# A change to a kernel

A Trainium2 kernel in Tile for eight cores. Each change is traced through the code before it is run; then its result is given, and at the end why.

## The inputs

From the reference program:

~~~python
D_MODEL = 1024
BATCH = 1
SEQ = 256
DEPTH = 2
HG_HEADS = 8
HG_DK = 128
HG_DV = 128
HG_WIDTH = HG_HEADS * HG_DK
HG_CHUNK = 64
ATT_Q_HEADS = 16
ATT_KV_HEADS = 4
ATT_GROUP = ATT_Q_HEADS // ATT_KV_HEADS
ATT_HEAD_DIM = 64
ATT_WIDTH = ATT_Q_HEADS * ATT_HEAD_DIM
ATT_KV_WIDTH = ATT_KV_HEADS * ATT_HEAD_DIM
WINDOW = 128
ATT_BLOCK = 128
ROPE_THETA = 500000.0
ROPE_DIM = ATT_HEAD_DIM // 4
FFN_HIDDEN = ((8 * D_MODEL // 3 + 255) // 256) * 256
EPS = 1e-6
MIN_F = 1e-30
IN_SIZES = (HG_WIDTH, HG_WIDTH, HG_WIDTH, HG_WIDTH, ATT_WIDTH, ATT_KV_WIDTH, ATT_KV_WIDTH, D_MODEL, D_MODEL)
IN_COLS = 4 * HG_WIDTH + ATT_WIDTH + 2 * ATT_KV_WIDTH + 2 * D_MODEL
kernel_name = "hgrn2_swa_sink_gated_hybrid"
_drawn_inputs = setup_float32
def setup_float32(seed: int = 0) -> dict:
    key = jax.random.key(0)
    ks = jax.random.split(key, 16)
    f32 = jnp.float32
    nrm = lambda k, shape, scale: jax.random.normal(k, shape, f32) * scale
    return {
        "x": nrm(ks[0], (BATCH, SEQ, D_MODEL), 1.0),
        "norm1": 1.0 + nrm(ks[1], (DEPTH, D_MODEL), 0.01),
        "w_in": nrm(ks[2], (DEPTH, D_MODEL, IN_COLS), D_MODEL ** -0.5),
        "lb_logits": nrm(ks[3], (DEPTH, HG_WIDTH), 0.5),
        "hg_norm": 1.0 + nrm(ks[4], (DEPTH, HG_WIDTH), 0.01),
        "attn_sinks": nrm(ks[5], (DEPTH, ATT_Q_HEADS), 0.5),
        "w_pa": nrm(ks[6], (DEPTH, HG_WIDTH, D_MODEL), HG_WIDTH ** -0.5),
        "w_pb": nrm(ks[7], (DEPTH, ATT_WIDTH, D_MODEL), ATT_WIDTH ** -0.5),
        "w_o": nrm(ks[8], (DEPTH, D_MODEL, D_MODEL), D_MODEL ** -0.5),
        "norm2": 1.0 + nrm(ks[9], (DEPTH, D_MODEL), 0.01),
        "w_gate": nrm(ks[10], (DEPTH, D_MODEL, FFN_HIDDEN), D_MODEL ** -0.5),
        "w_up": nrm(ks[11], (DEPTH, D_MODEL, FFN_HIDDEN), D_MODEL ** -0.5),
        "w_down": nrm(ks[12], (DEPTH, FFN_HIDDEN, D_MODEL), FFN_HIDDEN ** -0.5),
        "final_norm": 1.0 + nrm(ks[13], (D_MODEL,), 0.01),
    }
def setup_float32(seed=0):
    import zlib
    import numpy as np
    out = dict(_drawn_inputs(seed))
    spreads = {}
    factors = {'norm1': 7.145,
     'lb_logits': 3.563,
     'hg_norm': 8.0,
     'attn_sinks': 6.415,
     'norm2': 5.518,
     'final_norm': 5.487}
    for name, (base, spread) in spreads.items():
        noise = np.random.default_rng([zlib.crc32(name.encode()), seed]).standard_normal(out[name].shape)
        drawn = base * np.exp(spread * noise) if base else spread * noise
        out[name] = __import__('jax').numpy.asarray(drawn.astype(out[name].dtype))
    for name, factor in factors.items():
        out[name] = (out[name] * factor).astype(out[name].dtype)
    return out
def setup_inputs():
    return {k: jnp.asarray(v).astype(jnp.bfloat16) for k, v in setup_float32(0).items()}
~~~

## The kernel

This version passes the check below. Parts that the changes do not touch are left out, as marked.

~~~python
import math
import numpy as np
import ml_dtypes
from concourse import mybir
import concourse.bass as bass
ALU = mybir.AluOpType
ACT = mybir.ActivationFunctionType
AX = mybir.AxisListType
BF = mybir.dt.bfloat16
F32 = mybir.dt.float32
GROUP = [list(range(8))]
LN2 = math.log(2.0)
EPS = 1e-6
ZMIN = -69.07755279
PAT = "R p f -> S p R f"
HOP, PEHOP = 0.13, 0.24
LEAD = 8.0
def is_ap(x):
    return hasattr(x, "tensor") and hasattr(x, "ap") and hasattr(x, "offset")
def spans(ap):
    dims = [(int(a), int(b)) for a, b in ap.ap]
    ps = max(1, dims[0][0])
    lo = int(ap.offset) % ps if len(dims) > 1 else int(ap.offset)
    free = sorted((a, b) for a, b in dims[1:] if a and b > 1)
    ext, i = 1, 0
    while i < len(free) and (free[i][0] <= ext or i == 0):
        ext += free[i][0] * (free[i][1] - 1)
        i += 1
    starts = [lo]
    for a, b in free[i:]:
        starts = [x + a * j for x in starts for j in range(b)]
    return [(ap.tensor.name, x, x + ext) for x in starts]
def nfree(ap):
    n = 1
    for x in ap.shape[1:]:
        n *= int(x)
    return n
class Op:
    __slots__ = ("eng", "name", "run", "outs", "ins", "dur", "lat", "preds", "succs", "prio", "start", "end", "idx",
                 "tiles", "fixed", "bonus", "rdy")
class Recorder:
    def __init__(self, nc):
        self.nc, self.ops, self.tag_of, self.cap = nc, [], {}, {}
        self.psum = set()
        self.bonus = 0.0
    def tile(self, pool, space, shape, dt, name, tag=None, bufs=None, default=1):
        tag = tag or name
        t = pool.tile(shape, dt, name=name, tag=tag, bufs=bufs or default)
        nm = t[:].tensor.name
        self.tag_of[nm] = (space, tag)
        self.cap[(space, tag)] = bufs or default
        if space == "ps":
            self.psum.add(nm)
        return t
    def add(self, eng, name, run, outs, ins, dur, lat, fixed=None):
        o = Op()
        o.eng, o.name, o.run, o.dur, o.lat, o.fixed = eng, name, run, dur, lat, fixed
        o.outs, o.ins = [x for a in outs for x in spans(a)], [x for a in ins for x in spans(a)]
        o.idx = len(self.ops)
        o.bonus = self.bonus
        self.ops.append(o)
        return o
    def engine(self, eng, obj):
        rec = self
        class Proxy:
            def __getattr__(self, meth):
                def call(*a, **k):
                    outs = []
                    ins = []
                    args = list(a)
                    if "out" in k:
                        outs.append(k["out"])
                    else:
                        outs.append(args[0])
                        args = args[1:]
                    if k.get("accum_out") is not None:
                        outs.append(k["accum_out"])
                    ins += [x for x in args if is_ap(x)]
                    ins += [v for q, v in k.items() if q not in ("out", "accum_out") and is_ap(v)]
                    dur, lat = rec.cost(eng, meth, outs, ins, a, k)
                    rec.add(eng, meth, lambda: getattr(obj, meth)(*a, **k), outs, ins, dur, lat)
                return call
        return Proxy()
    def cost(self, eng, meth, outs, ins, a, k):
        ps = any(x.tensor.name in self.psum for x in ins)
        two = all("float32" not in str(x.dtype) for x in outs + ins)
        big = [x for x in ins if nfree(x) > 1 or nfree(outs[0]) == 1]
        n = max([nfree(x) for x in ins + outs])
        ptr = sum(1 for x in ins if nfree(x) == 1) if n > 1 else 0
        if eng == "PE":
            cols = int(k["rhs"].size() // k["rhs"].shape[0]) if False else (
                nfree(k["rhs"]) if meth == "matmul" else int(ins[0].shape[0]))
            return max(cols, 32) * 0.00047, PEHOP
        if eng == "ACT":
            acc = 0.093 if k.get("accum_out") is not None else 0
            return (0.051 if ps else 0.093) + n * 0.000833 + 0.093 * ptr + acc, HOP
        if eng == "DVE":
            if meth == "memset":
                return 0.07, HOP
            if meth == "reciprocal":
                return 0.08, HOP
            rate = 0.00104
            if meth in ("tensor_copy", "tensor_scalar"):
                if not ps:
                    rate /= 4 if two else 2
                elif two:
                    rate /= 2
            elif meth == "tensor_tensor" and two and not ps:
                rate /= 2
            return 0.068 + n * rate + 0.06 * ptr, HOP
        if eng == "POOL":
            return 0.1 + n * (0.0009 if meth == "tensor_copy" else 0.002), HOP
        return 0.1, HOP
    def schedule(self):
        ops = self.ops
        last_w, readers, last_pe = {}, {}, {}
        for o in ops:
            o.preds, o.succs = {}, []
            o.tiles = {n for n, _, _ in o.outs + o.ins if n in self.tag_of}
            def dep(p, lat):
                if p is not o:
                    o.preds[p.idx] = max(o.preds.get(p.idx, 0), lat)
            if o.eng == "PE":
                n = o.outs[0][0]
                if n in last_pe:
# ... lines 126 to 157 left out
        eng_free, left = {}, {o.idx: len(o.preds) for o in ops}
        ready_t = {o.idx: 0.0 for o in ops}
        cand = [o for o in ops if not left[o.idx]]
        done, tend = [], {}
        while cand:
            best = None
            ests = []
            for o in cand:
                t = max(ready_t[o.idx], eng_free.get(o.eng, 0.0))
                if o.fixed is not None:
                    t = o.fixed
                ok = True
                need = {}
                for n in o.tiles:
# ... lines 172 to 174 left out
                for tg, c in need.items():
                    fr = sorted(free_at[tg])
                    if len(fr) < c:
                        ok = False
                        break
                    t = max(t, fr[c - 1])
                if ok:
                    ests.append((t, o))
            assert ests, "slots: " + str([(o.name, [self.tag_of[n] for n in o.tiles if n not in held]) for o in cand][:9])
            tmin, o0 = min(ests, key=lambda e: (e[0], -e[1].prio))
            t, o = max(((t, o) for t, o in ests if o.eng == o0.eng and t <= tmin + 0.12), key=lambda e: e[1].prio)
            o.start, o.end = t, t + o.dur
            o.rdy = ready_t[o.idx]
            if o.fixed is None:
                eng_free[o.eng] = o.end
            cand.remove(o)
            done.append(o)
            for n in o.tiles:
                if n not in held:
                    held[n] = True
                    fr = free_at[self.tag_of[n]]
                    fr.remove(min(fr))
                users[n] -= 1
                tend[n] = max(tend.get(n, 0.0), o.end + HOP)
                if users[n] == 0:
                    free_at[self.tag_of[n]].append(tend[n])
            for s_ in o.succs:
                ready_t[s_.idx] = max(ready_t[s_.idx], o.end + s_.preds[o.idx])
                left[s_.idx] -= 1
                if not left[s_.idx]:
                    cand.append(s_)
        assert len(done) == len(ops)
        done.sort(key=lambda o: (o.start, o.idx))
        return done
def input_shard_spec():
    A = ("core_a", "core_b", "hbm")
    return {
        "w_pa": (None, None, A), "w_pb": (None, None, A), "w_o": (None, None, A),
        "w_gate": (None, None, A), "w_up": (None, None, A), "w_down": (None, A, None),
        "lb_logits": (None, A), "hg_norm": (None, A), "attn_sinks": (None, A),
        "norm2": (None, A), "final_norm": (A,),
    }
def bf(a):
    return np.ascontiguousarray(a).astype(ml_dtypes.bfloat16)
def const_tables():
    u = np.arange(128)[:, None]
    t = np.arange(128)[None, :]
    M = np.zeros((128, 9, 128), np.float32)
# ... lines 223 to 230 left out
    NEG = -1e30
    mbB = np.concatenate([np.where(t > u, 0.0, NEG), np.where(t <= u, 0.0, NEG)], 1)
    cb = np.concatenate([np.eye(128), M.reshape(128, -1), mask.reshape(128, -1),
                         mbB], 1)
    inv = 500000.0 ** (-np.arange(8) * 2.0 / 16)
# ... lines 236 to 240 left out
    rope = np.concatenate(tabs, 1).astype(np.float32)
    return bf(cb), rope
def kernel(tc, ins, outs):
    nc = tc.nc
    V, S, T, G = nc.vector, nc.scalar, nc.tensor, nc.gpsimd
    out = outs[0]
    cb_np, rope_np = const_tables()
    cb_d = nc.inline_tensor(cb_np)
    rope_d = nc.inline_tensor(rope_np)
    with tc.sbuf_pool(name="sb", bufs=1) as P, tc.sbuf_pool(name="wk", bufs=2) as W, \
            tc.psum_pool(name="ps", bufs=7) as PP:
        R = Recorder(nc)
        WP = W
        class W:
            @staticmethod
            def tile(shape, dt, name, tag=None, bufs=2):
                return R.tile(WP, "sb", shape, dt, name, tag, bufs)
        def bank(dt=F32, n=512):
            return R.tile(PP, "ps", [128, n], dt, "bk", "bk", 7)
        S.preload_act_table_set("natural_log_exp_and_others")
        EN = {"n": [], "t": 1.3}
        def arrive(dst, slow=1):
            n = int(dst.shape[0]) * nfree(dst) * 2
            EN["t"] += n * slow / 350e3
            R.add("LD", "load", lambda: None, [dst], [], 0.0, 0.0, fixed=EN["t"] + 2.0)
        def wload(dst, src, depth=None, slow=1):
            i = nc.sync.dma_start(out=dst, in_=src)
            arrive(dst, slow)
            if depth and len(EN["n"]) >= depth:
                tc.add_manual_dep(i.ins, EN["n"][-depth].ins.name, mybir.DependencyInfo(
                    mybir.DependencyClass.Sync, mybir.DependencyReason.DATA), reason="pace")
            EN["n"].append(i)
            return i
        xtok = [P.tile([128, 1024], BF, name=f"xtok{h}") for h in range(2)]
        ncb = cb_np.shape[1]
        cb = P.tile([128, ncb], BF, name="cb")
        gat = P.tile([32, 128], BF, name="gat")
        gat2 = P.tile([32, 128], BF, name="gat2")
        gat3 = P.tile([1, 128], BF, name="gat3")
        win = [P.tile([128, 8, 1024], BF, name=f"win{l}") for l in range(2)]
        xo = P.tile([128, 2, 128], BF, name="xo")
        lbr = P.tile([2, 128], BF, name="lbr")
        skr = P.tile([1, 4], BF, name="skr")
        fnr = P.tile([1, 128], BF, name="fnr")
        rope = P.tile([128, 2, 2, 16], F32, name="rope")
        wpa, wpb, wo, wg, wu, wd = [], [], [], [], [], []
        for l in range(2):
            for lst, nm in ((wpa, "w_pa"), (wpb, "w_pb"), (wo, "w_o")):
                lst.append(P.tile([128, 8, 128], BF, name=f"{nm}{l}"))
            for lst, nm in ((wg, "w_gate"), (wu, "w_up")):
                lst.append(P.tile([128, 8, 352], BF, name=f"{nm}{l}"))
            wd.append(P.tile([88, 4, 1024], BF, name=f"w_d{l}"))
        WCOL = dict(hf=(1024, 128, 0, 0), hq=(0, 128, 128, 0), hi=(2048, 128, 256, 0), ak=(5120, 64, 384, 1),
                    av=(5376, 64, 448, 1), hg=(3072, 128, 512, 0), ga=(5632, 128, 640, 0), gb=(6656, 128, 768, 0),
                    aq=(4096, 128, 896, 0))
        def load_win(l, names, depth=None):
            for n_ in names.split():
                off, n, dst, kv = WCOL[n_]
                base = off + ((pid >> 1) * 64 if kv else pid * 128)
                wload(win[l][:, :, dst:dst + n],
                      ins["w_in"][l][:, bass.ds(base, n)].rearrange("(k p) c -> p k c", p=128), depth, 2)
        def load_sq(l, names, depth=None):
            for t, nm in ((wpa, "w_pa"), (wpb, "w_pb"), (wo, "w_o")):
                if nm in names.split():
                    wload(t[l][:], ins[nm][l].rearrange("(k p) c -> p k c", p=128), depth, 2)
        def load_ffn(l, depth=None):
            for t, nm in ((wg, "w_gate"), (wu, "w_up")):
                for k in range(0, 8, 4):
                    wload(t[l][:, k:k + 4, :],
                          ins[nm][l][k * 128:(k + 4) * 128].rearrange("(k p) c -> p k c", p=128), depth)
        def load_wd(l, depth=None):
            for j in range(0, 4, 2):
                wload(wd[l][:, j:j + 2], ins["w_down"][l].rearrange("(p j) c -> p j c", j=4)[:, j:j + 2], depth)
        nc.scalar.dma_start(out=cb[:, 0:128], in_=cb_d[:, 0:128])
        nc.scalar.dma_start(out=gat[0:8, :], in_=ins["norm1"][0].rearrange("(k p) -> k p", p=128))
        nc.scalar.dma_start(out=gat2[0:2, :], in_=ins["norm2"][:, :])
        nc.scalar.dma_start(out=gat2[2:4, :], in_=ins["hg_norm"][:, :])
        for h in range(2):
            nc.sync.dma_start(out=xtok[h][:], in_=ins["x"][0, h * 128:(h + 1) * 128, :])
            arrive(xtok[h][:])
            if h == 0:
                arrive(cb[:, 0:128])
                arrive(gat[0:8, :])
                arrive(gat2[0:4, :])
        V, S, T, G = (R.engine(e, o) for e, o in (("DVE", nc.vector), ("ACT", nc.scalar), ("PE", nc.tensor),
                                                  ("POOL", nc.gpsimd)))
        pid = nc.sync.partition_id()
        load_win(0, "hf hq")
        wload(cb[:, 128:1280], cb_d[:, 128:1280])
        load_win(0, "hi ak av")
        wload(cb[:, 1280:], cb_d[:, 1280:])
        load_win(0, "hg aq")
        wload(rope[:], rope_d[:, :].rearrange("p (a b c) -> p a b c", a=2, b=2))
        wload(skr[:], ins["attn_sinks"][:, :].rearrange("a b -> (a b)").unsqueeze(0))
        load_win(0, "ga gb", 3)
        wload(gat3[:], ins["norm1"][1, bass.ds(pid * 128, 128)].unsqueeze(0), 3)
        load_sq(0, "w_pa w_pb", 3)
        wload(xo[:], ins["x"][0, :, bass.ds(pid * 128, 128)].rearrange("(h p) c -> p h c", p=128), 3)
        load_sq(0, "w_o", 3)
        wload(lbr[:], ins["lb_logits"][:, :], 3)
        wload(fnr[:], ins["final_norm"][:].unsqueeze(0), 3)
        load_ffn(0, 3)
        load_wd(0, 3)
        load_win(1, "hf hq hi ak av hg aq ga gb", 3)
        load_sq(1, "w_pa w_pb w_o", 3)
        load_ffn(1, 3)
        load_wd(1, 3)
        ident = cb[:, 0:128]
        Mc = cb[:, 128:128 + 9 * 128].rearrange("p (l t) -> p l t", l=9)
        msk = cb[:, 1280:1280 + 1024].rearrange("p (l t) -> p l t", l=8)
        mbA = cb[:, 2432:2560].unsqueeze(1).to_broadcast([128, 2, 128])
        mbB = cb[:, 2304:2560].unsqueeze(1).to_broadcast([128, 2, 256])
        kc = P.tile([128, 4], F32, name="kc")
        V.memset(kc[:, 0:1], 2.0 ** -40)
        V.memset(kc[:, 1:2], -40 * LN2)
        V.memset(kc[:, 2:3], EPS)
        V.memset(kc[:, 3:4], 0.0)
        b40, bm40, beps = kc[:, 0:1], kc[:, 1:2], kc[:, 2:3]
        ones = P.tile([128, 128], BF, name="ones")
        V.memset(ones[:], 1.0)
        pm = P.tile([2, 128], BF, name="pm")
        V.memset(pm[0:2, :], -1.0)
        V.memset(pm[0:1, :], 1.0)
        gps = bank(BF, 1024)
        T.transpose(gps[:, 0:8], gat[0:8, :], ident[0:8, 0:8])
        g1c = P.tile([128, 8], F32, name="g1c")
        V.tensor_copy(out=g1c[:], in_=gps[:, 0:8])
        gps2 = bank(BF, 1024)
        T.transpose(gps2[:, 0:4], gat2[0:4, :], ident[0:4, 0:4])
        gv = P.tile([128, 4], F32, name="gv")
        V.tensor_copy(out=gv[:], in_=gps2[:, 0:4])
        def rbuf(nm, shp, dt=BF):
            return P.tile(shp, dt, name=nm)
        X = {}
        for l in range(2):
            for h in range(2):
                if l:
                    X["x", l, h] = rbuf(f"Xx{l}{h}", [128, 8, 128])
                    X["xs", l, h] = rbuf(f"Xxs{l}{h}", [128, 8, 1], F32)
                for nm in ("oh", "oa", "mx", "x1"):
                    X[nm, l, h] = X[nm, 0, h] if l else rbuf(f"X{nm}{l}{h}", [128, 8, 128])
                X["x1s", l, h] = rbuf(f"Xx1s{l}{h}", [128, 8, 1], F32)
                X["hd", l, h] = X["hd", 0, h] if l else rbuf(f"Xhd{l}{h}", [128, 8, 128])
        for h in range(2):
            X["f", 2, h] = rbuf(f"Xf{h}", [128, 8, 128])
# ... lines 386 to 388 left out
        def sink_consts():
            lbp = bank()
            T.matmul(lbp[:, 0:4], lhsT=ones[0:1, :], rhs=skr[:], start=True, stop=True)
            sink = P.tile([128, 2, 2], F32, name="sink")
            V.tensor_copy(out=sink[:], in_=lbp[:, 0:4].rearrange("p (a b) -> p a b", a=2))
            nsink = P.tile([128, 2, 2], F32, name="nsink")
            V.tensor_scalar(nsink[:], sink[:], -1.0, None, ALU.mult)
            late.update(sink=sink, nsink=nsink)
        sink_consts()
        def late_consts():
            lbp = bank()
            T.matmul(lbp[:, 0:128], lhsT=pm[:], rhs=lbr[:], start=True, stop=True)
            T.matmul(lbp[:, 256:384], lhsT=ones[0:1, :], rhs=fnr[:], start=True, stop=True)
            T.matmul(lbp[:, 384:385], lhsT=gat3[:], rhs=ones[0:1, 0:1], start=True, stop=True)
            d = W.tile([128, 128], F32, name="lbd")
            V.tensor_scalar(d[:], lbp[:, 0:128], -ZMIN, None, ALU.min)
            lb = P.tile([128, 128], F32, name="lb")
            omlb = P.tile([128, 128], F32, name="omlb")
            le = W.tile([128, 128], F32, name="lbe")
            S.activation(le[:], d[:], ACT.Exp)
            ll = W.tile([128, 128], F32, name="lbl")
            S.activation(ll[:], le[:], ACT.Ln, bias=b40, scale=2.0 ** -40)
            S.activation(lb[:], ll[:], ACT.Exp, bias=bm40, scale=-1.0)
            V.tensor_tensor(omlb[:], le[:], lb[:], ALU.mult)
            fn = P.tile([128, 128], F32, name="fn")
            V.tensor_copy(out=fn[:], in_=lbp[:, 256:384])
            g1 = P.tile([128, 1], F32, name="g1")
            V.tensor_copy(out=g1[:], in_=lbp[:, 384:385])
            late.update(lb=lb, omlb=omlb, fn=fn, g1=g1)
        warm_ps = PP.tile([128, 512], F32, name="warm", bufs=1)
        def warm(n):
            for _ in range(n):
                nc.tensor.matmul(warm_ps[:], lhsT=ident, rhs=Mc[:, 0:4, :], start=True, stop=True)
        st = [dict(), dict()]
        vpad = [[P.tile([128, 192], BF, name=f"vpad{l}{h}") for h in range(2)] for l in range(2)]
        for l in range(2):
            for h in range(2):
                G.memset(vpad[l][h][:], 0.0)
        with tc.collective(replica_groups=GROUP, shared_outs=[X[k][:] for k in keys if not (k[0] in ('oh', 'oa', 'mx', 'x1', 'hd') and k[1])], sems=len(keys)) as cc:
            sem = {k: cc.sems[i] for i, k in enumerate(keys)}
            def bcast(k, src):
                dst = X[k]
                kw = dict(rearrange="R p S f -> S p R f") if k[0] == "hd" else dict(repeat=PAT)
                def go():
                    inc = cc.remote_dma_broadcast_einops(dst[:], src, remote_sem=sem[k], **kw)
                    cc.wait_inc(sem[k], inc, acquire=[dst[:]])
                n = 0.01 if k[0][-1] == "s" else 0.73
                R.add("POOL", "bcast", go, [dst[:]], [src], 0.06, 0.75 + n)
            def rstd_of(ssq, tag):
                r = W.tile([128, 1], F32, name="r" + tag, bufs=4)
                lnv = W.tile([128, 1], F32, name="ln" + tag, bufs=4)
                S.activation(lnv[:], ssq, ACT.Ln, bias=beps, scale=1.0 / 1024)
                S.activation(r[:], lnv[:], ACT.Exp, scale=-0.5)
                return r
            def rstd_from(k):
                s = W.tile([128, 1], F32, name="ssq8", bufs=4)
                V.tensor_reduce(s[:], X[k][:].rearrange("p r o -> p (r o)"), AX.X, ALU.add)
                return rstd_of(s[:], "x")
            def init(h):
                s = st[h]
                junk = W.tile([128, 1024], BF, name="junk", tag="E")
                ssq = W.tile([128, 1], F32, name="ssq0")
                S.activation(junk[:], xtok[h][:], ACT.Square, accum_out=ssq[:])
                tp = bank(BF, 1024)
                for k in range(8):
                    T.transpose(tp[:, k * 128:(k + 1) * 128], xtok[h][:, k * 128:(k + 1) * 128], ident)
                xT = W.tile([128, 8, 128], BF, name="xT0")
                V.tensor_tensor(xT[:], tp[:].rearrange("p (k t) -> p k t", k=8),
                                g1c[:].unsqueeze(2).to_broadcast([128, 8, 128]), ALU.mult)
                s["r"] = rstd_of(ssq[:], "x")
                s["xT"] = xT
            def own_x(h):
                tp = bank(BF, 1024)
                T.transpose(tp[:, 0:128], xo[:, h, :], ident)
                xres = P.tile([128, 128], F32, name=f"xres0{h}")
                S.copy(xres[:], tp[:, 0:128])
                st[h]["xres"] = xres
            def silu_parts(z, n, tag):
                e = W.tile([128, n], F32, name="e" + tag, tag="ee")
                S.activation(e[:], z, ACT.Exp, scale=-1.0)
                S.activation(e[:], e[:], ACT.Ln, bias=b40, scale=2.0 ** -40)
                S.activation(e[:], e[:], ACT.Exp, bias=bm40, scale=-1.0)
                return e
            def layer(h, l):
                s = st[h]
                if l == 0:
                    init(h)
                    yield
                    xT = s["xT"]
                else:
                    xT = X["x", l, h]
                pA = bank()
                def proj(p, c0, lo, hi):
                    for k in range(8):
                        T.matmul(p[:, lo:hi], lhsT=xT[:, k, :], rhs=win[l][:, k, c0 + lo:c0 + hi],
                                 start=k == 0, stop=k == 7)
                if l == 0:
                    proj(pA, 0, 0, 128)
                    r = s["r"][:]
                    yield
                else:
                    proj(pA, 0, 0, 512)
                    s["r"] = rstd_from(("xs", l, h))
                    r = s["r"][:]
                    yield
                zf = W.tile([128, 128], F32, name="zf")
                V.tensor_scalar(zf[:], pA[:, 0:128], r, ZMIN, ALU.mult, ALU.max)
                ef = W.tile([128, 128], F32, name="ef")
                S.activation(ef[:], zf[:], ACT.Exp, scale=-1.0)
                if l == 0:
                    proj(pA, 0, 128, 256)
                else:
                    pB = bank()
                    proj(pB, 512, 0, 512)
                yield
                lf1 = W.tile([128, 128], F32, name="lf1")
                S.activation(lf1[:], ef[:], ACT.Ln, bias=b40, scale=2.0 ** -40)
                lf = W.tile([128, 128], BF, name="lf")
                zq = W.tile([128, 128], F32, name="zq")
                if l == 0:
                    V.tensor_scalar(lf[:], lf1[:], 40 * LN2, -1.0, ALU.add, ALU.mult)
                else:
                    le = W.tile([128, 128], F32, name="le")
# ... lines 512 to 514 left out
                    V.tensor_tensor(ef[:], ef[:], late["omlb"][:], ALU.mult)
                V.tensor_scalar(zq[:], pA[:, 128:256], r, ZMIN, ALU.mult, ALU.max)
                yield
                lo = h
                E = W.tile([128, 8, 128], BF, name="E")
                ebs = []
                for b in range(2):
                    eb = bank()
                    T.matmul(eb[:], lhsT=lf[:], rhs=Mc[:, lo + 4 * b:lo + 4 * b + 4, :], start=True, stop=True)
                    ebs.append(eb)
                S.activation(lf1[:], lf1[:], ACT.Exp, bias=bm40, scale=-1.0)
                eq = W.tile([128, 128], F32, name="eq")
                S.activation(eq[:], zq[:], ACT.Exp, scale=-1.0)
                S.activation(eq[:], eq[:], ACT.Ln, bias=b40, scale=2.0 ** -40)
                qkk = W.tile([128, 2, 128], BF, name="qkk")
# ... lines 530 to 539 left out
                qkT = W.tile([128, 2, 128], BF, name="qkT")
                for i in (1, 0):
                    T.transpose(tq[:, i * 128:(i + 1) * 128], qkk[:, i, :], ident)
                vb = W.tile([128, 128], BF, name="vb", bufs=4)
# ... lines 544 to 551 left out
                qk = W.tile([128, 3, 64], BF, name="qk")
                S.activation(qk[:, 2, :], pA[:, 384:448], ACT.Copy, scale=r)
                S.activation(qk[:, 0:2, :], pB[:, 384:512].rearrange("p (a b) -> p a b", a=2), ACT.Copy, scale=r)
                QE = W.tile([128, 8, 128], BF, name="QE")
                KE = W.tile([128, 8, 128], BF, name="KE", bufs=3)
# ... lines 557 to 567 left out
                t1 = W.tile([128, 3, 16], F32, name="t1")
                t2 = W.tile([128, 3, 16], F32, name="t2")
# ... lines 570 to 591 left out
                if h == 1:
                    scx = bank()
                    T.matmul(scx[:, 0:128], lhsT=st[0]["KE"][:, 0, :], rhs=QE[:, 7, :], start=True, stop=True)
                    SX = W.tile([128, 128], BF, name="SX")
                    S.copy(SX[:], scx[:, 0:128])
                z2 = W.tile([128, 384], F32, name="z2", tag="zz")
# ... lines 598 to 600 left out
                Sm = W.tile([128, 8, 128], BF, name="Sm")
# ... lines 602 to 608 left out
                aT = W.tile([64, 3, 128], BF, name="aT", bufs=3)
# ... lines 610 to 625 left out
                slg = W.tile([128, 128], F32, name="slg")
                V.tensor_tensor(slg[:], z2[:, 0:128], sg2[:, 0:128], ALU.mult)
                mx = W.tile([128, 2], F32, name="mx")
                nm = W.tile([128, 2], F32, name="nm")
                es = W.tile([128, 2], F32, name="es")
                ls = W.tile([128, 2], F32, name="ls")
# ... lines 632 to 634 left out
                jk2 = W.tile([128, 128], BF, name="jk2")
                osq = W.tile([128, 1], F32, name="osq")
                S.activation(jk2[:], o[:, 0:128], ACT.Square, accum_out=osq[:])
                ol = W.tile([128, 1], F32, name="ol")
                orr = W.tile([128, 1], F32, name="orr")
# ... lines 640 to 642 left out
                og = W.tile([128, 128], BF, name="og")
                V.scalar_tensor_tensor(og[:], o[:, 0:128], orr[:], slg[:], ALU.mult, ALU.mult)
                pr = W.tile([128, 2, 256], BF, name="pr")
# ... lines 646 to 651 left out
                oh = W.tile([128, 128], BF, name="oh")
                V.tensor_scalar(oh[:], to[:, 0:128], gv[:, 2 + l:3 + l], None, ALU.mult)
                bcast(("oh", l, h), oh[:])
                sgb = W.tile([128, 2, 128], BF, name="sgb")
# ... lines 656 to 666 left out
                pT = W.tile([128, 512], BF, name="pT")
# ... lines 668 to 677 left out
                oab = W.tile([128, 128], BF, name="oab")
# ... lines 679 to 683 left out
                gT = W.tile([128, 2, 128], BF, name="gT")
# ... lines 685 to 693 left out
                m1 = W.tile([128, 2, 128], F32, name="m1")
                V.tensor_tensor(m1[:], y[:, 0:256].rearrange("p (a c) -> p a c", a=2), gT[:], ALU.mult)
                mxb = W.tile([128, 128], BF, name="mxb")
                V.tensor_tensor(mxb[:], m1[:, 0, :], m1[:, 1, :], ALU.add)
                bcast(("mx", l, h), mxb[:])
                yield
                po = bank()
                for k in range(8):
                    T.matmul(po[:, 0:128], lhsT=wo[l][:, k, :], rhs=X["mx", l, h][:, k, :], start=k == 0, stop=k == 7)
                def resid(psum, old, g, kx, ks, tag):
                    x1 = W.tile([128, 128], F32, name="xr" + tag, bufs=3)
                    V.tensor_tensor(x1[:], psum, old, ALU.add)
                    xg = W.tile([128, 128], BF, name="xg" + tag)
                    V.tensor_scalar(xg[:], x1[:], g, None, ALU.mult)
                    bcast(kx, xg[:])
                    sq = W.tile([128, 128], BF, name="sq" + tag)
                    S.activation(sq[:], x1[:], ACT.Square)
                    ps = bank()
                    T.matmul(ps[:, 0:1], lhsT=sq[:], rhs=ones[:, 0:1], start=True, stop=True)
                    sp = W.tile([128, 1], F32, name="sp" + tag)
                    S.copy(sp[:], ps[:, 0:1])
                    bcast(ks, sp[:])
                    return x1
                x1 = resid(po[:, 0:128], s["xres"][:], gv[:, l:l + 1], ("x1", l, h), ("x1s", l, h), "a")
                yield
# ... lines 719 to 723 left out
                z3 = W.tile([128, 352], F32, name="z3", tag="zz")
                V.tensor_scalar(z3[:], pg[:, 0:352], r2[:], ZMIN, ALU.mult, ALU.max)
                sg3 = silu_parts(z3[:], 352, "3")
                ur = W.tile([128, 352], F32, name="ur")
                V.scalar_tensor_tensor(ur[:], pu[:, 0:352], r2[:], z3[:], ALU.mult, ALU.mult)
                yield
                hd = W.tile([128, 352], BF, name="hd")
                V.tensor_tensor(hd[:], ur[:], sg3[:], ALU.mult)
                th = bank(BF, 1024)
                for j in range(4):
                    T.transpose(th[0:88, j * 128:(j + 1) * 128], hd[:].rearrange("p (q j) -> p j q", j=4)[:, j, :], ident)
                hT = W.tile([88, 4, 128], BF, name="hT")
                thv = th[0:88, 0:512].rearrange("p (j t) -> p j t", j=4)
                S.copy(hT[:, 0:2], thv[:, 0:2])
                V.tensor_copy(out=hT[:, 2:4], in_=thv[:, 2:4])
                hp = W.tile([128, 8, 128], BF, name="hp")
                for b in range(2):
                    pd = bank()
                    for j in range(4):
                        T.matmul(pd[:], lhsT=hT[:, j, :], rhs=wd[l][:, j, b * 512:(b + 1) * 512],
                                 start=j == 0, stop=j == 3)
                    dv = hp[:, 4 * b:4 * b + 4, :]
                    pv = pd[:].rearrange("p (s c) -> p s c", s=4)
                    if b == 0:
                        V.tensor_copy(out=dv, in_=pv)
                    else:
                        S.copy(dv, pv)
                bcast(("hd", l, h), hp[:])
                yield
                H = X["hd", l, h]
                pd = bank()
                if l == 0:
                    for k in range(8):
                        T.matmul(pd[:, 0:128], lhsT=H[:, k, :], rhs=ident, start=k == 0, stop=k == 7)
                    s["xres"] = resid(pd[:, 0:128], x1[:], late["g1"][:], ("x", 1, h), ("xs", 1, h), "b")
                    yield
                else:
                    x1b = W.tile([128, 128], BF, name="x1bf")
                    G.tensor_copy(out=x1b[:], in_=x1[:])
                    T.matmul(pd[:, 0:128], lhsT=x1b[:], rhs=ident, start=True, stop=False)
                    for k in range(8):
                        T.matmul(pd[:, 0:128], lhsT=ident, rhs=H[:, k, :], start=False, stop=k == 7)
                    xf = W.tile([128, 128], BF, name="xf")
                    V.tensor_tensor(xf[:], pd[:, 0:128], late["fn"][:], ALU.mult)
                    bcast(("f", 2, h), xf[:])
                    jk = W.tile([128, 128], BF, name="jk3")
                    sp = W.tile([128, 1], F32, name="spf")
                    S.activation(jk[:], pd[:, 0:128], ACT.Square, accum_out=sp[:])
                    bcast(("fs", 2, h), sp[:])
                    yield
                    rf = rstd_from(("fs", 2, h))
                    ob = xtok[h]
                    V.tensor_scalar(ob[:], X["f", 2, h][:].rearrange("p r c -> p (r c)"), rf[:], None, ALU.mult)
                    R.add("SP", "store", lambda: nc.sync.dma_start(out=out[0, h * 128:(h + 1) * 128, :], in_=ob[:]),
                          [], [ob[:]], 0.6, 2.5)
            def half(h):
                for l in range(2):
                    yield from layer(h, l)
            E_ = mybir.EngineType
            late_consts()
            for l in range(2):
                for h in range(2):
                    R.bonus = LEAD * (1 - h)
                    for _ in layer(h, l):
                        pass
            R.bonus = 0.0
            with tc.manual_schedule(engines={E_.PE, E_.Activation, E_.DVE, E_.Pool}):
                pe_end = None
                for o in R.schedule():
                    if o.eng == "PE":
                        if pe_end is not None and o.start - pe_end > 0.8:
                            warm(min(6, int((o.start - pe_end) * 0.45 / 0.24)))
                        pe_end = o.end
                    print("OPS", o.eng, o.name, o.outs[0][0] if o.outs else "", round(o.start + 8.6, 2), round(o.dur, 3), "rdy", round(o.rdy + 8.6, 2), o.bonus)
                    if o.name == "bcast": print("MODEL", o.outs[0][0], round(o.start + 8.6, 2))
                    o.run()
~~~

## The check

Each version is built for the chip and then run in the instruction-level simulator with its race detector on. The run must end, and the outputs must be finite and agree with the reference within bounds. A version can fail by a data race, a semaphore race, a deadlock, NaN or inf, wrong values, a read of memory that it has not written, or a refusal by the build. The simulator fills memory that was never written with NaN and refuses most reads of bytes that still belong to an earlier tile. Tile gives a tile its slot at its first write; tiles of one tag take their slots in the order in which the code first writes them, while other ready work may be reordered; a deadlock over slots is found when the kernel is built. The race detector takes semaphore waits and drains, with what follows from them, as order. Queue order serves between TensorE's matmuls and transposes, except in the row-tile case below; on another engine it does not order a compute instruction's write after an earlier compute instruction's read, whatever the distance. It also counts as data races, when nothing orders them, two engines on one PSUM bank and 32-partition quadrant, reads included; two matmuls from different row tiles of one tiling mode into one bank and quadrant; and two Pool instructions in which different Q7 cores both read or both write the same 16 partitions, the cores being counted from each operand's start partition. A wait on an engine's compute instruction covers its earlier compute instructions. Most reads of SBUF or PSUM bytes last written under another tensor's name are refused, padding included.

## Change 1, to the kernel above

~~~diff
--- before.py
+++ after.py
@@ -18,6 +18,8 @@
 def is_ap(x):
     return hasattr(x, "tensor") and hasattr(x, "ap") and hasattr(x, "offset")
 def spans(ap):
+    if isinstance(ap, str):
+        return [(ap, 0, 1)]
     dims = [(int(a), int(b)) for a, b in ap.ap]
     ps = max(1, dims[0][0])
     lo = int(ap.offset) % ps if len(dims) > 1 else int(ap.offset)
@@ -258,19 +260,11 @@
         def bank(dt=F32, n=512):
             return R.tile(PP, "ps", [128, n], dt, "bk", "bk", 7)
         S.preload_act_table_set("natural_log_exp_and_others")
-        EN = {"n": [], "t": 1.3}
-        def arrive(dst, slow=1):
+        def arrive(dst, at):
+            R.add("LD", "load", lambda: None, [dst], [], 0.0, 0.0, fixed=at)
+        def wload(dst, src, slow=1):
             n = int(dst.shape[0]) * nfree(dst) * 2
-            EN["t"] += n * slow / 350e3
-            R.add("LD", "load", lambda: None, [dst], [], 0.0, 0.0, fixed=EN["t"] + 2.0)
-        def wload(dst, src, depth=None, slow=1):
-            i = nc.sync.dma_start(out=dst, in_=src)
-            arrive(dst, slow)
-            if depth and len(EN["n"]) >= depth:
-                tc.add_manual_dep(i.ins, EN["n"][-depth].ins.name, mybir.DependencyInfo(
-                    mybir.DependencyClass.Sync, mybir.DependencyReason.DATA), reason="pace")
-            EN["n"].append(i)
-            return i
+            R.add("DMA", "load", lambda: nc.sync.dma_start(out=dst, in_=src), [dst], [], max(0.02, n * slow / 350e3), 2.0)
         xtok = [P.tile([128, 1024], BF, name=f"xtok{h}") for h in range(2)]
         ncb = cb_np.shape[1]
         cb = P.tile([128, ncb], BF, name="cb")
@@ -293,37 +287,38 @@
         WCOL = dict(hf=(1024, 128, 0, 0), hq=(0, 128, 128, 0), hi=(2048, 128, 256, 0), ak=(5120, 64, 384, 1),
                     av=(5376, 64, 448, 1), hg=(3072, 128, 512, 0), ga=(5632, 128, 640, 0), gb=(6656, 128, 768, 0),
                     aq=(4096, 128, 896, 0))
-        def load_win(l, names, depth=None):
+        def load_win(l, names):
             for n_ in names.split():
                 off, n, dst, kv = WCOL[n_]
                 base = off + ((pid >> 1) * 64 if kv else pid * 128)
-                wload(win[l][:, :, dst:dst + n],
-                      ins["w_in"][l][:, bass.ds(base, n)].rearrange("(k p) c -> p k c", p=128), depth, 2)
-        def load_sq(l, names, depth=None):
+                src = ins["w_in"][l][:, bass.ds(base, n)].rearrange("(k p) c -> p k c", p=128)
+                for k in ((0, 8),) if kv else ((0, 4), (4, 8)):
+                    wload(win[l][:, k[0]:k[1], dst:dst + n], src[:, k[0]:k[1], :], 2)
+        def load_sq(l, names):
             for t, nm in ((wpa, "w_pa"), (wpb, "w_pb"), (wo, "w_o")):
                 if nm in names.split():
-                    wload(t[l][:], ins[nm][l].rearrange("(k p) c -> p k c", p=128), depth, 2)
-        def load_ffn(l, depth=None):
+                    src = ins[nm][l].rearrange("(k p) c -> p k c", p=128)
+                    for k in (0, 4):
+                        wload(t[l][:, k:k + 4], src[:, k:k + 4], 2)
+        def load_ffn(l):
             for t, nm in ((wg, "w_gate"), (wu, "w_up")):
                 for k in range(0, 8, 4):
                     wload(t[l][:, k:k + 4, :],
-                          ins[nm][l][k * 128:(k + 4) * 128].rearrange("(k p) c -> p k c", p=128), depth)
-        def load_wd(l, depth=None):
-            for j in range(0, 4, 2):
-                wload(wd[l][:, j:j + 2], ins["w_down"][l].rearrange("(p j) c -> p j c", j=4)[:, j:j + 2], depth)
+                          ins[nm][l][k * 128:(k + 4) * 128].rearrange("(k p) c -> p k c", p=128))
+        def load_wd(l):
+            for j in range(4):
+                wload(wd[l][:, j:j + 1], ins["w_down"][l].rearrange("(p j) c -> p j c", j=4)[:, j:j + 1])
         nc.scalar.dma_start(out=cb[:, 0:128], in_=cb_d[:, 0:128])
         nc.scalar.dma_start(out=gat[0:8, :], in_=ins["norm1"][0].rearrange("(k p) -> k p", p=128))
         nc.scalar.dma_start(out=gat2[0:2, :], in_=ins["norm2"][:, :])
         nc.scalar.dma_start(out=gat2[2:4, :], in_=ins["hg_norm"][:, :])
         for h in range(2):
             nc.sync.dma_start(out=xtok[h][:], in_=ins["x"][0, h * 128:(h + 1) * 128, :])
-            arrive(xtok[h][:])
-            if h == 0:
-                arrive(cb[:, 0:128])
-                arrive(gat[0:8, :])
-                arrive(gat2[0:4, :])
-        V, S, T, G = (R.engine(e, o) for e, o in (("DVE", nc.vector), ("ACT", nc.scalar), ("PE", nc.tensor),
-                                                  ("POOL", nc.gpsimd)))
+            arrive(xtok[h][:], 2.9 + 0.9 * h)
+        arrive(cb[:, 0:128], 3.2)
+        arrive(gat[0:8, :], 3.3)
+        arrive(gat2[0:4, :], 3.4)
+        R.add("DMA", "busy", lambda: None, [], [], 3.0, 0.0)
         pid = nc.sync.partition_id()
         load_win(0, "hf hq")
         wload(cb[:, 128:1280], cb_d[:, 128:1280])
@@ -332,19 +327,21 @@
         load_win(0, "hg aq")
         wload(rope[:], rope_d[:, :].rearrange("p (a b c) -> p a b c", a=2, b=2))
         wload(skr[:], ins["attn_sinks"][:, :].rearrange("a b -> (a b)").unsqueeze(0))
-        load_win(0, "ga gb", 3)
-        wload(gat3[:], ins["norm1"][1, bass.ds(pid * 128, 128)].unsqueeze(0), 3)
-        load_sq(0, "w_pa w_pb", 3)
-        wload(xo[:], ins["x"][0, :, bass.ds(pid * 128, 128)].rearrange("(h p) c -> p h c", p=128), 3)
-        load_sq(0, "w_o", 3)
-        wload(lbr[:], ins["lb_logits"][:, :], 3)
-        wload(fnr[:], ins["final_norm"][:].unsqueeze(0), 3)
-        load_ffn(0, 3)
-        load_wd(0, 3)
-        load_win(1, "hf hq hi ak av hg aq ga gb", 3)
-        load_sq(1, "w_pa w_pb w_o", 3)
-        load_ffn(1, 3)
-        load_wd(1, 3)
+        load_win(0, "ga gb")
+        wload(gat3[:], ins["norm1"][1, bass.ds(pid * 128, 128)].unsqueeze(0))
+        load_sq(0, "w_pa w_pb")
+        wload(xo[:], ins["x"][0, :, bass.ds(pid * 128, 128)].rearrange("(h p) c -> p h c", p=128), 2)
+        load_sq(0, "w_o")
+        wload(lbr[:], ins["lb_logits"][:, :])
+        wload(fnr[:], ins["final_norm"][:].unsqueeze(0))
+        load_ffn(0)
+        load_wd(0)
+        load_win(1, "hf hq hi ak av hg aq ga gb")
+        load_sq(1, "w_pa w_pb w_o")
+        load_ffn(1)
+        load_wd(1)
+        V, S, T, G = (R.engine(e, o) for e, o in (("DVE", nc.vector), ("ACT", nc.scalar), ("PE", nc.tensor),
+                                                  ("POOL", nc.gpsimd)))
         ident = cb[:, 0:128]
         Mc = cb[:, 128:128 + 9 * 128].rearrange("p (l t) -> p l t", l=9)
         msk = cb[:, 1280:1280 + 1024].rearrange("p (l t) -> p l t", l=8)
@@ -432,8 +429,8 @@
                 def go():
                     inc = cc.remote_dma_broadcast_einops(dst[:], src, remote_sem=sem[k], **kw)
                     cc.wait_inc(sem[k], inc, acquire=[dst[:]])
-                n = 0.01 if k[0][-1] == "s" else 0.73
-                R.add("POOL", "bcast", go, [dst[:]], [src], 0.06, 0.75 + n)
+                R.add("POOL", "bcast", go, ["trig" + str(k)], [src], 0.06, 0.37)
+                R.add("DMA", "xfer", lambda: None, [dst[:]], [src, "trig" + str(k)], 0.01 if k[0][-1] == "s" else 0.73, 0.35)
             def rstd_of(ssq, tag):
                 r = W.tile([128, 1], F32, name="r" + tag, bufs=4)
                 lnv = W.tile([128, 1], F32, name="ln" + tag, bufs=4)
@@ -787,13 +784,22 @@
                     for _ in layer(h, l):
                         pass
             R.bonus = 0.0
-            with tc.manual_schedule(engines={E_.PE, E_.Activation, E_.DVE, E_.Pool}):
-                pe_end = None
-                for o in R.schedule():
+            SYNC = mybir.DependencyInfo(mybir.DependencyClass.Sync, mybir.DependencyReason.DATA)
+            with tc.manual_schedule(engines={E_.PE, E_.Activation, E_.DVE, E_.Pool, E_.SP}):
+                pe_end, recent, inst = None, [], {}
+                order = R.schedule()
+                key = {o.idx: (o.start - 1.2 if o.eng == "DMA" and o.name == "load" else o.start, o.idx) for o in order}
+                for o in sorted(order, key=lambda o: key[o.idx]):
+                    print("OPS", o.eng, o.name, o.outs[0][0] if o.outs else "", round(o.start + 8.6, 2), round(o.dur, 3), "rdy", round(o.rdy + 8.6, 2), o.bonus)
+                    if o.name == "bcast": print("MODEL", o.idx, round(o.start + 8.6, 2))
                     if o.eng == "PE":
                         if pe_end is not None and o.start - pe_end > 0.8:
                             warm(min(6, int((o.start - pe_end) * 0.45 / 0.24)))
                         pe_end = o.end
-                    print("OPS", o.eng, o.name, o.outs[0][0] if o.outs else "", round(o.start + 8.6, 2), round(o.dur, 3), "rdy", round(o.rdy + 8.6, 2), o.bonus)
-                    if o.name == "bcast": print("MODEL", o.outs[0][0], round(o.start + 8.6, 2))
-                    o.run()
+                    i = o.run()
+                    if o.eng in ("DVE", "ACT") and o.start > 6.0:
+                        recent.append((o.end, i))
+                    if o.eng == "DMA" and o.name == "load" and o.start > 9.0:
+                        gate = [x for x in recent if x[0] <= o.start - 1.2][-1:]
+                        for _, g_ in gate:
+                            tc.add_manual_dep(i.ins, g_.ins.name, SYNC, reason="pace")
~~~

### Trace

1. Hunks in order.
 - `spans`: a string argument returns `[(ap, 0, 1)]`.
 - `arrive`/`wload`: `arrive(dst, at)` is a fixed-time record. `wload` no longer issues; it records an op on engine "DMA" whose `run` issues `nc.sync.dma_start`. The depth-3 pacing dependency is gone.
 - `load_win`, `load_sq`, `load_ffn`, `load_wd`: wide loads split in two over k, and `wd` in four over j.
 - Head: arrivals at 2.9, 3.2, 3.3, 3.4 and 3.8, plus a "busy" op. `V, S, T, G` are rebound after the loads.
 - `bcast`: the Pool op writes only `"trig" + str(k)`; an empty "xfer" op writes `dst[:]` in the model.
 - Emission: SP joins `manual_schedule`, ops are sorted by `key`, and late loads get a manual dependency on a DVE or ACT instruction.

2. Do the string operands break the recorder? `spans("trig('oh', 0, 0)")` gives one interval. `o.tiles` keeps only names in `tag_of`, so the trigger takes no slot. The `cost` function is not called for direct `R.add`. The xfer's input list mixes an AP and a string, and `spans` is called per element. The PE branch reads `o.outs[0][0]`, and no PE op has empty outputs. "busy" has empty outs and ins; "store" already has empty outs, and the print guards with `if o.outs`. Part of `schedule` is left out, so its interval matching is not judged.

3. Do deferred lambdas catch the wrong variables? `lambda: nc.sync.dma_start(out=dst, in_=src)` closes over the parameters of one `wload` call, so each load has its own pair. In `load_win` the loop variable `src` is passed by value. `pid` is read once, before any deferred load, and `base` is an expression on it. Only its lowering moves later on the same SP engine. That closes as far as the printed lines reach; the lowering is the builder's.

4. Do the split loads cover every byte? For hf, dst is 0..128 with k 0..4 and then 4..8, giving [128,4,128] each, and src is cut by the same k. For ak, the tuple is `((0, 8),)`, one load of [128,8,64] at 384. The last column, aq, covers 896..1024 in both halves. `load_sq` covers k 0..4 and 4..8. `load_wd` covers j = 0,1,2,3 with [88,1,1024] against the same slice of `(p j) c`; 88·4 = 352 rows is one core's share. All destination bytes are written once, with source and destination shapes equal.

5. Does a reader see its load in the model? The span of win[:,0:4,0:128] has free dims (1,128) and (1024,4). The first extends to 128, 1024 is larger, so four starts result, one per k. A projection reading `win[l][:, k, 0:128]` overlaps exactly one. For `w_pa`, dims (1,128),(128,4) merge to 512 elements. A slice `wd[:, j:j+1]` has its count-1 dim filtered and spans 1024. These loads are recorded before `sink_consts`, the first consumer of skr, and before `ident` is used. The fixed arrivals for xtok, cb[:,0:128], gat and gat2 describe DMAs still issued eagerly.

6. Does sorting by `key` place a read before its load? A load's key is its start minus 1.2, so it only moves earlier; its reader starts no earlier than the load's end plus 2.0. Emission therefore has the write first, and Tile inserts the wait on DMA completion. Moving a load earlier could pass an earlier reader or writer of the same bytes, but every deferred load's destination is a bufs=1 tile from `P` whose bytes have one load and no other writer. No write-after-read exists there. Non-load ops keep (start, idx) order, as before, so the order of first writes within a tag still matches the model's slot order.

7. `bcast` no longer names `dst` as an output, while `go` still writes it. Can layer 1's broadcast be emitted before layer 0's readers of a shared buffer? X["oh",1,h] is X["oh",0,h]; likewise oa, mx, x1, hd. The layer 1 `oh` source is built from `proj` over X["x",1,h]. That needs the l=0 `resid`, which reads X["hd",0,h], whose source `hp` needs the gate and up products, which need x1, then mx, then the layer 0 reads of oh and oa. Every layer 0 reader is an ancestor of the layer 1 source, and `src` remains an input of the Pool op. So emission order holds by data. For other cores, the sender has first received x from every core through `wait_inc`, and each core sends x after its own reads. That closes the cross-core side on the same chain.

8. Can a consumer be emitted before `go`? A consumer of X[k] depends on xfer, and xfer on the trigger written by the bcast op. Hence bcast start + 0.06 + 0.37 ≤ xfer start, and xfer end + 0.35 ≤ consumer start. The acquire in `go` is therefore emitted before the reader. The semaphores `sem[k]` and their single use per key are unchanged.

9. Source slot: could `oh` or `hp` be overwritten while still being sent? Both bcast and xfer list `src`, so the model holds the slot until xfer's end + HOP, and Tile tracks the real read by the DMA instruction. No new exposure.

10. Does the gate close a cycle? A load with start above 9.0 is gated by the last entry of `recent` with end ≤ start − 1.2. `recent` holds only instructions already emitted, so the dependency points backwards. SP issues in emission order; a blocked load holds later loads and the stores. Whatever the gate needs was emitted before it, including loads earlier on SP. First trip: a load at 9.1 has a gate ended by 7.9; if `recent` is empty the slice is empty. The last loads behave alike. All cores run the same emission order, so remote waits also point to earlier sends. No cycle.

11. Are `i.ins` and `g_.ins.name` available? `Proxy.call` records a lambda returning the engine call's value, and `wload`'s lambda returns the `dma_start` value. The DMA value had `.ins` before the change. For DVE and ACT the attribute is assumed by this line alone. The xfer, busy and LD runs return None but never reach either use.

12. DMA rules: sources and destinations are HBM and SBUF, with no cast, on SP (HWDGE). The Trainium skill's DMA page says two DMAs on one queue are not ordered, but the split loads write disjoint bytes, so pacing was not needed for correctness. Partition steps stay in dim 0. No SBUF or PSUM tile is added, so space is unchanged.

13. Residual risk: new model times change the greedy order. `assert ests` could stop the build if all candidates lack slots; while loads remain they are candidates without slots. Whether the tags can jam later depends on left-out lines and is not shown by the printed ones. PE order within one bank tile is kept by `last_pe`, which guards accumulation groups.

14. Forecast: a pass. The riskiest new access is the layer 1 write into a shared X buffer without `dst` in the Pool op's outputs; `xT = X["x", l, h]` closes it, since the source descends from all earlier readers. The remaining doubts are the slot assertion and SP under `manual_schedule`.

Verdict before the run: it passes the check (chance of passing: 77 in 100).

### Result

The version read memory that it had not written, or went out of bounds.

~~~text
concourse.bass_interp.WorkerFailure: Worker process crashed during simulation: 1 (exit code 1), 2 (exit code 1), 3 (exit code 1), 6 (exit code 1), 7 (exit code 1), 8 (exit code 1)
Worker 1 raised RuntimeError: Attempt to read data for sbuf tensor cb_108 (id: 8) accessed memory that's uninitialized
(The other workers' errors are in this exception's `raised`, and on stderr.)
~~~

## Trying a fix

Worker 1 read bytes of `cb_108`, the tile `cb`, before they were written. Columns 128:1280 used to be loaded when `wload` was called, ahead of the emission loop; now `wload` only records the DMA and the loop issues it. Recorded readers follow it through their dependencies, but `warm` calls `nc.tensor.matmul` directly with `rhs=Mc[:, 0:4, :]`, which is columns 128:640. It is no op of the model, so nothing places it after that load. A PE gap above 0.8 emits it at once, likely during the early weight loads; Tile by itself does not make this read wait for a write not yet emitted. A repair can give `warm` 512 columns written before the loop. `xtok[1]` is loaded eagerly, needs no space, and leaves the deferred loads alone. `ident`, its other operand, is also eager; no other printed compute read bypasses the recorder.

~~~diff
--- before.py
+++ after.py
@@ -416,5 +416,5 @@
         def warm(n):
             for _ in range(n):
-                nc.tensor.matmul(warm_ps[:], lhsT=ident, rhs=Mc[:, 0:4, :], start=True, stop=True)
+                nc.tensor.matmul(warm_ps[:], lhsT=ident, rhs=xtok[1][:, 0:512], start=True, stop=True)
         st = [dict(), dict()]
         vpad = [[P.tile([128, 192], BF, name=f"vpad{l}{h}") for h in range(2)] for l in range(2)]
~~~

Both operands of `warm` now come from DMAs issued before the loop, so Tile waits for their data. The matmul keeps 512 bfloat16 columns and its unread output. The final write through `ob = xtok[h]` gains a wait on earlier warm matmuls, pointing backwards in emission, so no cycle arises. Counts and space are unchanged. The build already completed, so slot allocation passed; a race hidden behind the stopped simulation is the main remaining risk. Chance of passing: 86 in 100.

The patched version passed the check.

The run confirms that `warm` was the reader of the unwritten bytes: the patch changes its `rhs` alone. It does not show when the warm-ups run, and the patched version was not run on a chip. It cures the fault and keeps the deferred loads whole. It gives up some independence: a warm-up waits for the DMA into `xtok[1]`, and the last `ob` write of `h == 1` waits for earlier warm-ups. "Likely during the early weight loads" was a guess, since `prio` is left out.

## Why change 1 failed

In straight code Tile by itself orders a read only after a write that has already been traced. Before change 1, `wload` issued its DMA when called, so program order placed the write ahead of the whole emission loop and protected even a matmul that the recorder never saw. `warm_ps` is never read in the printed lines, so on a chip stale operands would only feed a discarded result: likely only the checker objects.

The trace in hindsight. Step 6 went wrong, on a reader that step 5 left out. Step 5 says "These loads are recorded before `sink_consts`", and step 6 says "Emission therefore has the write first". The first is true, but covers recorded ops only; the second does not hold for `warm`. Nor does step 6's "No write-after-read exists there": a warm-up emitted before the load of `cb[:, 128:1280]` reads bytes that this load writes later. It was assumed that every reader of a load's destination passes through the recorder.

`warm` stands in the printed code, and the emission loop inserts it on a PE gap alone. No step visited it. Listing the direct `nc.` calls that read a deferred destination would have shown it; whether a warm-up precedes the load then depends on the emission order, which nothing ties to this read.

Step 10 says `recent` holds instructions "already emitted", which is right; step 14's ranking put the shared X buffers first and missed the reader that no dependency covers.

To carry over. When a load issued at once becomes an op emitted later by a scheduler, list every reader of its destination that bypasses the scheduler, here the warm-up matmuls, and check that each is emitted after the load.
